# A change to a kernel

A Trainium2 kernel in raw Bass. Each change is traced through the code before it is run; then its result is given, and at the end why.

## The inputs

From the reference program:

~~~python
D_MODEL = 1024
BATCH = 1
SEQ = 512
DEPTH = 1
GRID_W = 64
CTX_LEN = 256
N_MIXERS = 4
EPS = 1e-6
N_MOD = 6
FNET_GROUPS = 4
FNET_GROUP_DIM = D_MODEL // FNET_GROUPS
NA_HEADS = 16
NA_HEAD_DIM = D_MODEL // NA_HEADS
NA_WIN_ROWS = 8
NA_WIN_COLS = 16
SG_CHUNK = 128
SG_GROUPS = 4
SG_DIM = D_MODEL
SG_GROUP_DIM = SG_DIM // SG_GROUPS
ATT_HEADS = 16
ATT_KV_HEADS = 4
ATT_GROUP = ATT_HEADS // ATT_KV_HEADS
ATT_HEAD_DIM = D_MODEL // ATT_HEADS
ATT_Q_BLOCK = 128
ROPE_THETA = 10000.0
FFN_DIM = 2816
FFN_CONV = 3
MIX_WIDTH = D_MODEL
RWKV_WIDTH = MIX_WIDTH // 2
POOL_WIDTH = MIX_WIDTH - RWKV_WIDTH
HEAD_SIZE = 64
N_HEADS = RWKV_WIDTH // HEAD_SIZE
D_DECAY_LORA = max(32, int(round(1.8 * RWKV_WIDTH ** 0.5 / 32)) * 32)
D_AAA_LORA = max(32, int(round(1.8 * RWKV_WIDTH ** 0.5 / 32)) * 32)
D_GATE_LORA = max(32, int(round(0.6 * RWKV_WIDTH ** 0.8 / 32)) * 32)
POOL_WINDOWS = (2, 4, 8, 16)
N_POOL_GROUPS = len(POOL_WINDOWS)
RWKV_COLS = sum(SPLIT_SIZES[:6])
def setup_inputs(seed=0):
    out = dict(first_inputs(seed))
    for name, value in second_inputs(seed + 1).items():
        if name != "x":
            out[name + "_2"] = value
    return out
def setup_inputs(seed=0):
    import zlib
    import numpy as np
    out = dict(_drawn_inputs(seed))
    spreads = {}
    factors = {'b_mod': 4.217,
     'g_norm_mix': 8.0,
     'g_norm_ffn': 7.515,
     'b_ffn_conv': 38.191,
     'w_lora_up_2': 7.835,
     'a0_2': 4.908,
     'ln_b_2': 8.0,
     'k_k_2': 3.08}
    for name, (base, spread) in spreads.items():
        noise = np.random.default_rng([zlib.crc32(name.encode()), seed]).standard_normal(out[name].shape)
        drawn = base * np.exp(spread * noise) if base else spread * noise
        out[name] = jnp.asarray(drawn.astype(out[name].dtype))
    for name, factor in factors.items():
        out[name] = (out[name] * factor).astype(out[name].dtype)
    return out
~~~

## The kernel

This version passes the check below. Parts that the changes do not touch are left out, as marked.

~~~python
from contextlib import ExitStack
import numpy as np
import concourse.bass as bass
from concourse import mybir
P = 128
T = 512
D = 1024
KT = D // P
F = 2816
FT = F // P
TT_ = T // P
FG = 256
# ... lines 13 to 30 left out
NSYS = 2 * NCP
IN_ORDER = [("wa", 0), ("gx", 0), ("k", 0), ("k", 1), ("k", 2), ("k", 3), ("v", 0), ("v", 1), ("r", 0), ("r", 1), ("pool", 0), ("r", 2),
            ("r", 3), ("v", 2), ("v", 3), ("pool", 1), ("pool", 2), ("pool", 3)]
IN_FIRST = {"wa": 1536, "gx": 1600, "k": 512, "r": 0, "v": 1024, "pool": 1696}
IN_STARTS = [IN_FIRST[name] + P * p for name, p in IN_ORDER]
IN_SHIFTED = [unit for unit in IN_ORDER if unit[0] != "pool"]
NRW = len(IN_SHIFTED)
IN_STARTS_RW = [IN_FIRST[name] + P * p for name, p in IN_SHIFTED]
U_DFT = 0
U_FNET = 1
U_UP0 = U_FNET + KT
U_DN0 = U_UP0 + 2 * FT
U_UP1 = U_DN0 + FT
U_DN1 = U_UP1 + 2 * FT
U_IN = U_DN1 + FT
U_OUT = U_IN + len(IN_STARTS)
U_UP2 = U_OUT + KT
U_DN2 = U_UP2 + 2 * FT
NU = U_DN2 + FT
RING = 4
AHEAD = 3
LOW_PARTS = 4
# ... lines 53 to 58 stand in the diff
F_POOL = 4
X0_POOL = 4
VEC = {}
NVEC = 0
for _name, _n in (("c", KT), ("b_mod", 6 * KT), ("g_mix", KT), ("g_ffn", KT), ("conv", 3 * FT), ("b_conv", FT),
                  ("g_ffn1", KT), ("g_in", KT), ("mu", len(IN_STARTS_RW)), ("w0", PAIRS), ("a0", PAIRS),
                  ("k_k", PAIRS), ("k_a", PAIRS), ("r_k", PAIRS), ("ln_w", PAIRS), ("ln_b", PAIRS),
                  ("pool_scale", len(WINDOWS)), ("g_ffn2", KT), ("g_mid", KT), ("g_last", KT), ("eps", 1), ("gn_eps", 1)):
    VEC[_name] = NVEC
    NVEC += _n
NCONST = 3 * P + len(WINDOWS) * PADW
NMASK = 2 * P
def seq_bank(m):
    return m % 7
ACC_BANK = 4
DC_BANK = 3
def high_turn(t):
    return t + 1 + (t > 1) + (t > 2)
def chan_bank(t):
    return (t + 1) % 7
def fnet_bank(m):
    return (2, 3, 6, 0, 1)[m % 5]
# ... lines 81 to 84 left out
STATS = ("f0", "mid", "f1", "x2", "f2")
# ... lines 86 to 88 left out
    last, turns, res = {}, {}, []
# ... lines 90 to 99 left out
        last[n] = i
# ... lines 101 to 103 left out
        self.bank, self.AA, self.MBR, self.MK, self.G1, self.BT, self.KT, self.VT = bank, AA, MBR, MK, G1, BT, KT, VT
        self.GH, self.MT, self.TT, self.X, self.S, self.RP = GH, MT, TT, X, S, RP
# ... lines 106 to 142 left out
def build(nc, a_vec, a_const, a_mask, a_x, a_xt, a_cs, a_wmod, a_w, a_lora, a_pool, out):
# ... lines 144 to 146 left out
    MUL, ADD, SUB, MAX = ALU.mult, ALU.add, ALU.subtract, ALU.max
    with ExitStack() as ctx:
# ... lines 149 to 163 left out
        xT = view("xT", [P, KT, T], o_x)
# ... lines 165 to 181 left out
        ident, ones, bones = const[:, 0:P], const[:, P:2 * P], const[:, 2 * P:3 * P]
# ... lines 183 to 186 left out
        def v(name, i=0, n=1):
            return vec[:, VEC[name] + i:VEC[name] + i + n]
# ... lines 189 to 227 left out
        o_tb = o_misc + 4 * 4 * T
        def tiles(name, first, n=1):
            return view(name, [P, n, T], o_hid + 4 * T * first)
        rAR = view("rAR", [P, 2, PAIRS, T], o_hid)
        rA, rR = rAR[:, 0, :, :], rAR[:, 1, :, :]
        rB, rK = tiles("rB", 8, 4), tiles("rK", 12, 4)
        rV, rBonus, rG = tiles("rV", 16, 4), tiles("rBonus", 20, 4), tiles("rG", 24, 4)
        pooled = tiles("pooled", 28, 4)
        pk = [tiles(f"pk{p}", n)[:, 0, :] for p, n in enumerate((32, 33, 30, 31))]
        sq = [t[:, 0, :] for t in (tiles("sq0", 34), tiles("sq1", 35), tiles("sq2", 18), tiles("sq3", 19))]
        rt, rkt = tiles("rt", 36, 2), tiles("rkt", 38, 2)
        wa, gx, scan_mask = tiles("wa", 39), tiles("gx", 40), tiles("scan_mask", 41)
        pads = view("pads", [P, 2, T + 4], o_misc + 4 * (T + PADW))
        lora = view("lora", [P, 2, RW], o_acc)
        g_lora = view("g_lora", [P, RW], o_tb)
        w_pool = view("w_pool", [P, len(WINDOWS), P], o_tb + 4 * T)
        pool_b = view("pool_b", [P, PADW + T], o_sums + 1280)
        pool_c = view("pool_c", [P, PADW + T], o_misc)
        pchunk = fresh("pchunk", [P, PAIRS, NCH])
        norms = fresh("norms", [P, PAIRS, NSYS])
        one_minus_mu = small[:, 0:NRW]
# ... lines 249 to 254 stand in the diff
        tri_m = view("tri_m", [P, SB, SB], o_hid + 32 * t4)
        tri_x = view("tri_x", [P, SB, SB], o_hid + 34 * t4)
        tri_p = view("tri_p", [P, SB * SB // 4], o_tb)
        off = view("off", [P, PAIRS * NSYS, SB], o_acc)
        cent = sumsq[:, P:2 * P]
        def half_set(n, **places):
            def w(name, shape):
                return view(f"{name}{n}", shape, places[name])
            return Buffers(
                bank=4 * n, AA=w("AA", [P, 4 * NCP, HS]), MBR=w("MBR", [P, 2, NCP, CH]), MK=w("MK", [P, 2, 2, NCP, CH]),
                G1=w("G1", [P, NCP, 2, P]), BT=w("BT", [P, T]), KT=w("KT", [P, T]), VT=w("VT", [P, T]), GH=w("GH", [P, 2, NSYS, HS]),
                MT=w("MT", [P, NCH, P]), TT=w("TT", [P, NSYS, CH]), X=w("X", [P, NSYS, CH]), S=w("S", [P, NCH, HS]), RP=w("RP", [P, T]))
        sets = [half_set(0, AA=o_act, MBR=o_act + 2 * t4, MK=o_act + 3 * t4, G1=o_act + 5 * t4, BT=o_act + 7 * t4, KT=o_act + 8 * t4, VT=o_act + 9 * t4,
                         GH=o_act + 10 * t4, MT=o_act + 12 * t4, RP=o_act + 14 * t4, TT=o_hid + 36 * t4, X=o_hid + 38 * t4, S=o_hid + 40 * t4),
                half_set(1, AA=o_whi + 6 * t4, G1=o_whi + 2 * t4, MBR=o_whi, VT=o_whi + t4, MT=o_whi + 4 * t4, MK=o_wlo, GH=o_wlo + 2 * t4,
                         RP=o_wlo + 4 * t4, BT=o_wlo + 6 * t4, KT=o_wlo + 7 * t4, TT=o_hid + 37 * t4, X=o_hid + 39 * t4, S=o_hid + 41 * t4)]
        masks = sumsq[:, 0:2 * CH].rearrange("p (k t) -> p k t", t=CH)
        def triangle_block(copy, p, e):
            r = slice(e * SB, (e + 1) * SB)
            copy(sets[p % 2].TT[r, :, e % 2 * SB:(e % 2 + 1) * SB].rearrange("q (h c) t -> q h c t", h=2), systems_of(tri_t, p)[r]).then_inc(sem("tri_blocks"), 1)
        def over_chunks(tile, n):
            return tile.unsqueeze(1).unsqueeze(1).to_broadcast([tile.shape[0], 2, n, tile.shape[1]])
        ps = ctx.enter_context(nc.psum_tensor("ps", [P, 8, T], f32))
        sems = {}
        def sem(name):
            if name not in sems:
                sems[name] = ctx.enter_context(nc.semaphore(name))
            return sems[name]
        raw_full = [sem(f"raw_full{i}") for i in range(RING)]
        wm_full = [sem(f"wm_full{i}") for i in range(15)]
        wm_place = wm_places()
        def wm_buf(n):
            tensor, first = [x for x in ((wm_ring, 0), (wm_early, 3), (wm_mid, 7), (wm_mid2, 13), (wm_late, 15)) if x[1] <= n][-1]
            return tensor[:, n - first, :]
        mod_accs = {SH1: (mod_acc, None), SC1: (mod_acc2, None), GT1: (mod_acc, SH1), SH2: (mod_acc3, None), SC2: (mod_acc, GT1), GT2: (mod_acc3, SH2)}
        def acc_of(vv):
            return mod_accs[vv][0][:, :]
        def running_sum(vv):
            return ps[:, ACC_BANK:ACC_BANK + 2, :].rearrange("p b t -> p (b t)") if vv in (GT1, SH2, SC2) else acc_of(vv)
        hi_done, lo_done = sem("hi_done"), sem("lo_done")
        unit_used = sem("unit_used")
        tensor_step, vector_step, scalar_step, pool_step = ([sem(f"{e}_step{i}") for i in range(2)] for e in ("tensor", "vector", "scalar", "pool"))
        v_chain, a_chain = sem("v_chain"), sem("a_chain")
        block = ctx.enter_context(nc.Block())
        def step_waits(eng, p):
            def on(sems_, steps):
                return lambda name: eng.wait_ge(sems_[p % 2], at(steps, p, name))
            return on(tensor_step, PE_STEPS), on(vector_step, VE_STEPS), on(scalar_step, AC_STEPS), lambda name: eng.wait_ge(pool_step[p % 2], pool_at(p, name))
        def ffn_sems(s):
            names = ["down_tile", "x_new", "nx_sq", "nx_sum"]
# ... lines 305 to 310 stand in the diff
            for t in range(TT_):
                sp.dma_start(x_tok[:, t, :], a_x[t * P:(t + 1) * P, :]).then_inc(sem(f"loaded_x{t}"), 16)
                sp.dma_start(cs_raw[:, t, 0:NSIN + 1], a_cs[:, t, 0:NSIN + 1]).then_inc(sem(f"loaded_cs{t}"), 16)
                sp.dma_start(cs_raw[:, t, NSIN + 1:NY], a_cs[:, t, NCOS + 1:NCOS + NSIN]).then_inc(sem(f"loaded_cs{t}"), 16)
            def load_unit(u):
                if u >= RING:
                    sp.wait_ge(lo_done, u - RING + 1)
                sp.dma_start(raw[:, u % RING, :], a_w[u]).then_inc(raw_full[u % RING], 16)
            def load_wm(i):
                n, flag, _, before = wm_place[i]
                if before == BY_COLUMN:
                    sp.wait_ge(sem("mod_mm"), mod_turn(SH1))
                elif before is not None:
                    sp.wait_ge(sem("wm_used"), sums_through(before))
                sp.dma_start(wm_buf(n), a_wmod[MOD_ORDER[i // KT] * KT + i % KT]).then_inc(wm_full[flag], 16)
            for i in range(2 * KT):
                load_wm(i)
                if i == 3:
                    sp.dma_start(const[:, :], a_const).then_inc(sem("loaded_once"), 16)
                if i == 6:
                    load_unit(0)
            for u in range(1, RING):
                load_unit(u)
            u = RING
            for i in range(2 * KT, 5 * KT):
                if i == 2 * KT:
                    sp.wait_ge(sem("seq_mm"), KT)
                load_wm(i)
                if i == 3 * KT - 1:
                    sp.wait_ge(sem("wm_used"), sums_through(2 * KT - 3))
                    sp.dma_start(xT[:, :, :], a_xt).then_inc(sem("loaded_once"), 16)
# ... lines 342 to 345 left out
            def load_through(first, last):
# ... lines 347 to 351 left out
                if turns > 1:
                    with sp.Fori(0, turns) as i:
                        for j in range(RING):
                            sp.wait_ge(lo_done, i * RING + (n + j - RING + 1))
                            sp.dma_start(raw[:, j, :], a_w[bass.ds(i * RING + (n + j), 1)].rearrange("a p n -> p (a n)")).then_inc(raw_full[j], 16)
                    n += turns * RING
                while n < last:
                    load_unit(n)
                    n += 1
            sp.wait_ge(sem("chan_mm"), KT + 1)
            for i in range(5 * KT, 5 * KT + 4):
                load_wm(i)
            load_through(u, U_UP0 + 7)
            for i in range(5 * KT + 4, 6 * KT - 1):
                load_wm(i)
            load_through(U_UP0 + 7, U_UP0 + 11)
            load_wm(6 * KT - 1)
            load_through(U_UP0 + 11, U_UP0 + 20)
            sp.wait_ge(sem("mod_mm"), 6)
            sp.dma_start(lora[:, :, :], a_lora[:, 0:2, :]).then_inc(sem("loaded_lora"), 16)
            sp.dma_start(g_lora[:, :], a_lora[:, 2, :]).then_inc(sem("loaded_lora"), 16)
            sp.dma_start(w_pool[:, :, :], a_pool).then_inc(sem("loaded_lora"), 16)
            load_through(U_UP0 + 20, U_IN + 6)
            sp.wait_ge(sem("stat"), turn_of("f1"))
            for o in range(2):
                q = slice(o * CH, (o + 1) * CH)
# ... lines 378 to 387 stand in the diff
                pool.wait_ge(hi_done, u + 1)
                for q in range(LOW_PARTS):
                    c = slice(q * D // LOW_PARTS, (q + 1) * D // LOW_PARTS)
                    ins = nc.gpsimd.tensor_tensor(w_lo[:, slot, c], raw[:, slot, c], w_hi[:, slot, c].bitcast(f32), SUB)
                    ins.then_inc(lo_done if q == LOW_PARTS - 1 else sem("lo_part"), 1)
            def low_through(first, last):
                n = first
                while n % RING and n < last:
                    low(n, n % RING)
                    n += 1
                turns = (last - n) // RING
                if turns > 1:
                    with pool.Fori(0, turns) as i:
                        for j in range(RING):
                            low(i * RING + (n + j), j)
                    n += turns * RING
                while n < last:
                    low(n, n % RING)
                    n += 1
            def sum_squares(stage, u):
                s, done = ffn_sems(stage), stage * FT
                for m in range(1, KT - stage):
# ... lines 410 to 412 left out
                    if m > 1:
                        pool.wait_ge(s["nx_sum"], m - 1)
                    nc.gpsimd.tensor_tensor(sumsq[:, :], sq_buf[:, 0, :] if m == 1 else sumsq[:, :], sq_buf[:, m, :], ADD).then_inc(s["nx_sum"], 1)
# ... lines 416 to 475 left out
            nc.gpsimd.tensor_tensor(cent, cent, ident, ADD).then_inc(sem("centre"), 1)
# ... lines 477 to 502 left out
            def second_factor(p):
# ... lines 504 to 508 left out
                for e in (0, 2):
                    r = slice(e * SB, (e + 1) * SB)
# ... lines 511 to 528 left out
            for b_ in (pool_b, pool_c):
                n_chain[0] += 1
                nc.gpsimd.memset(b_[:, 0:PADW], 0.0).then_inc(sem("pool_chain"), 1)
                pool.wait_ge(sem("pool_chain"), n_chain[0])
            for g in range(len(WINDOWS)):
                pooling(g, WINDOWS[g])
            second_factor(2)
            second_factor(3)
            gated(0)
            gated(1)
            gated(2)
            out_low("N")
            out_low("RO")
            out_low("RO")
            gated(3)
            out_low("Y")
            low_through(u_next, NU)
            f2 = ffn_sems(2)
            for h in range(2):
                x = slice(h * HALF, (h + 1) * HALF)
                for m in range(1, KT - h):
                    pool.wait_ge(f2["nx_sq"], h * KT + m + 1)
# ... lines 551 to 556 stand in the diff
                act.wait_ge(s, n)
            def high(u, slot, turn, first=False):
                act.wait_ge(raw_full[slot], 16 * (turn + 1))
                if not first:
                    act.wait_ge(unit_used, u - RING + 1)
                nc.scalar.activation(w_hi[:, slot, :], raw[:, slot, :], ACT.Copy).then_inc(hi_done, 1)
            def high_n(u):
                if u < NU:
                    high(u, u % RING, u // RING, u < RING)
            n_chain = [0]
            def chain(ins):
                n_chain[0] += 1
                ins.then_inc(a_chain, 1)
                act.wait_ge(a_chain, n_chain[0])
            after(sem("loaded_vec"), 16)
            nc.scalar.activation(c_silu, v("c", 0, KT), ACT.Silu).then_inc(sem("c_silu"), 1)
            nc.scalar.activation(small[:, 48:49], v("eps"), ACT.Sqrt)
            for t in range(TT_):
                after(sem(f"loaded_x{t}"), 16)
                chain(nc.scalar.activation(junk[:, :], x_tok[:, t, :], ACT.Square, accum_out=x_ss[:, t:t + 1]))
                nc.scalar.activation(x_ss[:, t:t + 1], x_ss[:, t:t + 1], ACT.Sqrt, bias=v("eps"), scale=1.0 / D).then_inc(sem("x_sd"), 1)
                nc.scalar.activation(xn_hi[:, t * D:(t + 1) * D], x_tok[:, t, :], ACT.Copy).then_inc(sem("in_hi"), 1)
                after(sem(f"loaded_cs{t}"), 32)
                after(sem("x_rstd"), t + 1)
                nc.scalar.activation(cs_hi[:, t * NY:(t + 1) * NY], cs_raw[:, t, :], ACT.Copy, scale=x_ss[:, t:t + 1]).then_inc(sem("in_hi"), 1)
            high_n(0)
            after(sem("cs_lo"), TT_)
            def y_out(m):
                after(sem("seq_mm"), m + 1)
                nc.scalar.activation(y_raw[:, m, :], ps[:, seq_bank(m), :], ACT.Copy).then_inc(sem("y_raw"), 1)
            def y_high(m):
                after(sem("y_raw"), m + 1)
                nc.scalar.activation(y_hi[:, m * NY + 1:(m + 1) * NY], y_raw[:, m, 1:NY], ACT.Copy, scale=gain[:, m:m + 1]).then_inc(sem("y_hi"), 1)
            def q_out(t):
# ... lines 591 to 593 left out
                nc.scalar.activation(q_buf[:, t % 4, :], ps[:, chan_bank(t), NSIN:T], ACT.Copy).then_inc(sem("q_new"), 1)
            def f_high(t):
                after(sem("f_new"), t + 1)
                nc.scalar.activation(act_hi[:, t, 1:T], f_buf[:, t, 1:T], ACT.Copy).then_inc(sem("f_hi"), 1)
            for m in range(KT - 1):
                y_out(m)
# ... lines 600 to 602 left out
            y_out(KT - 1)
# ... lines 604 to 613 left out
            nc.scalar.activation(dc_column(y_hi), y_dc, ACT.Copy).then_inc(sem("f_hi"), 1)
# ... lines 615 to 617 left out
            nc.scalar.activation(dc_tiles(act_hi), dc_products(), ACT.Copy).then_inc(sem("f_hi"), 1)
# ... lines 619 to 624 left out
            def squares(s_new, s_sq, m, dst, ready=None):
# ... lines 626 to 628 left out
                nc.scalar.activation(dst, xT[:, m, :], ACT.Square).then_inc(s_sq, 1)
# ... lines 630 to 637 left out
            def root(which):
                after(sem("stat"), turn_of(which))
                nc.scalar.activation(rstd[:, :], ps[:, 6, :], ACT.Sqrt, bias=v("eps"), scale=1.0 / D).then_inc(sem("sd"), 1)
            high_n(U_UP0 + AHEAD)
            after(sem("y_stat"), 1)
            nc.scalar.activation(norms[:, 0, 0:TT_], ps[:, 2, 0:TT_], ACT.Sqrt, bias=v("eps"), scale=1.0 / D).then_inc(sem("y_sd"), 1)
            after(sem("y_inv"), 1)
            nc.scalar.activation(x0_wide[:, :, :], norms[:, 0, 0:TT_].unsqueeze(2).to_broadcast([P, TT_, P]), ACT.Copy).then_inc(sem("y_wide"), 1)
# ... lines 646 to 648 left out
            def ffn(stage, u_up, u_dn):
                s, done = ffn_sems(stage), stage * FT
                def up_pair(i, first):
                    for q in range(2):
# ... lines 653 to 657 left out
                        if stage == 0:
# ... lines 659 to 661 left out
                            nc.scalar.activation(g_buf[:, q, :], ps[:, 2 * q, :], ACT.Identity, bias=b_conv(j), scale=tap(1, j)).then_inc(s["c1"], 1)
# ... lines 663 to 665 left out
                        nc.scalar.activation(hid_hi[:, bass.ds(j * T, T)], g_buf[:, q, :], ACT.Copy).then_inc(s["hid_hi"], 1)
# ... lines 667 to 675 left out
            def next_input(s, m, g):
                if m == KT - 1:
                    high_n(U_IN + 1)
                after(s["x_new"], m + 1)
                nc.scalar.activation(act_hi[:, m, :], xT[:, m, :], ACT.Copy, scale=v(g, m)).then_inc(s["nx_hi"], 1)
                nc.scalar.activation(sq_buf[:, m, :], xT[:, m, :], ACT.Square).then_inc(s["nx_sq"], 1)
# ... lines 682 to 687 left out
            for m in range(KT):
                if m == KT - 1:
                    high_n(U_UP1 + 1)
                after(s0["x_new"], m + 1)
                nc.scalar.activation(act_hi[:, m, :], xT[:, m, :], ACT.Copy, scale=g_both[:, m:m + 1]).then_inc(s0["nx_hi"], 1)
                nc.scalar.activation(sq_buf[:, m, :], xT[:, m, :], ACT.Square).then_inc(s0["nx_sq"], 1)
# ... lines 694 to 696 left out
            nc.scalar.activation(sumsq[:, :], ps[:, 6, :], ACT.Sqrt, bias=v("eps"), scale=1.0 / D).then_inc(sem("sd"), 1)
# ... lines 698 to 704 left out
            def own_share(name, p, dst):
# ... lines 706 to 711 left out
                nc.scalar.activation(dst, pads[:, i % 2, 1:T + 1], ACT.Copy, scale=one_minus_mu[:, i:i + 1]).then_inc(sem("in_part"), 1)
# ... lines 713 to 719 left out
            def key_gain(p):
                after(sem("za_read"), p + 1)
                nc.scalar.activation(rBonus[:, p, :], rB[:, p, :], ACT.Identity, bias=one_minus_ka[:, p:p + 1], scale=v("k_a", p)).then_inc(sem("key_gain"), 1)
            def exponentials(p):
                after(sem("cs_ready"), p + 1)
                chain(nc.scalar.activation(pchunk[:, p, :], rR[:, p, CH - 1:T:CH], ACT.Exp, scale=-KAPPA))
                nc.scalar.activation(rK[:, p, :], rR[:, p, :], ACT.Exp, scale=KAPPA)
                nc.scalar.activation(rA[:, p, :], rA[:, p, :], ACT.Exp, scale=-KAPPA).then_inc(sem("exps"), 1)
                nc.scalar.activation(rR[:, p, :], rR[:, p, :], ACT.Exp, scale=-KAPPA).then_inc(sem("exps"), 1)
            def key_square(p):
                in_new("k", p)
                nc.scalar.activation(sq[p], pk[p], ACT.Square, scale=v("k_k", p)).then_inc(sem("sq_ready"), 1)
# ... lines 732 to 734 left out
            def widen(p):
                after(sem("nr_inv"), 1)
                nc.scalar.activation(sq[p].rearrange("q (s k) -> q s k", k=HS), norms[:, p, :].unsqueeze(2).to_broadcast([P, NSYS, HS]), ACT.Copy).then_inc(sem("nr_wide"), 1)
            def gate_out(p):
                after(sem("g_mm"), p + 1)
                nc.scalar.activation(rG[:, p, :], ps[:, 6 + p % 2, :], ACT.Copy).then_inc(sem("g_read"), 1)
            def tri_out(pp):
                after(sem("tri_mm"), 2 * pp + 2)
                src = ps[:, 4 + 2 * pp:6 + 2 * pp, :].rearrange("q h (n t) -> q h n t", t=CH)
                dst = slice(pp * 2 * NSYS, (pp + 1) * 2 * NSYS)
                for e in range(4):
                    r = slice(e * SB, (e + 1) * SB)
                    ins = nc.scalar.activation(tri_g[r, dst, :].rearrange("q (h n) t -> q h n t", h=2), src[r, :, :, e % 2 * SB:(e % 2 + 1) * SB], ACT.Copy)
                ins.then_inc(sem("tri_left"), 1)
            def tri_off(pp):
                src = ps[:, 4 + 2 * pp:6 + 2 * pp, :].rearrange("q h (n t) -> q h n t", t=CH)
                dst = slice(pp * 2 * NSYS, (pp + 1) * 2 * NSYS)
                for e in range(2):
                    r = slice(e * CH, e * CH + SB)
                    for x in range(2):
                        q = slice(crossed(x, e) * CH, crossed(x, e) * CH + SB)
                        ins = nc.scalar.activation(off[r, dst, :].rearrange("q (h n x) t -> q h n x t", h=2, x=2)[:, :, :, x, :],
                                                   src[q, :, :, SB:CH].rearrange("q h (n x) t -> q h n x t", x=2)[:, :, :, x, :], ACT.Copy)
# ... lines 758 to 815 left out
            def pair(p):
# ... lines 817 to 822 left out
                def copy(name, dst, bank, *pattern, **sizes):
                    pe_did(name)
                    src = ps[:, b.bank + bank, :]
                    did(name, nc.scalar.activation(dst, src.rearrange(*pattern, **sizes) if pattern else src, ACT.Copy))
                return pe_did, ve_did, b, did, copy
            def front(p):
# ... lines 829 to 838 left out
                did("AVa", nc.scalar.activation(b.AA[:, 2 * NCP:3 * NCP, :], ps[:, b.bank + 2, 0:HALF].rearrange("q (s k) -> q s k", k=HS), ACT.Copy))
                yield
                pe_did("G1")
                did("G1a", nc.scalar.activation(b.G1[:, 0:2, :, :], ps[:, b.bank, :].rearrange("q (c h t) -> q c h t", c=2, h=2), ACT.Copy))
# ... lines 843 to 846 left out
                did("Wa", nc.scalar.activation(b.W[:, 0:2, :, :], ps[:, b.bank + 2, :].rearrange("q (c h t) -> q c h t", c=2, h=2), ACT.Copy))
                yield
                pe_did("GH")
                did("GHa", nc.scalar.activation(b.GH[:, :, 0:4, :], ps[:, b.bank, :].rearrange("q (s g k) -> q g s k", s=4, g=2), ACT.Copy))
            def back(p):
                pe_did, ve_did, b, did, copy = pair(p)
                def state(c):
                    pe_did("N" if c == 0 else f"S{c}")
                    o = c // 2 * HS
                    did(f"S{c}", nc.scalar.activation(b.S[:, c, :], ps[:, b.bank + 2 + c % 2, o:o + HS], ACT.Copy, scale=pchunk[:, p, c:c + 1]))
# ... lines 857 to 865 left out
                for name, o in (("sq1", 1), ("sq", 0)):
# ... lines 867 to 870 left out
                    did(name, nc.scalar.activation(rK[:, p, :].rearrange("q (c o t) -> q o c t", o=2, t=CH)[:, o, :, :],
                                                   ps[:, b.bank + o, HALF:].rearrange("q (c t) -> q c t", t=CH), ACT.Square))
                yield
                pe_did("var")
                did("sd", nc.scalar.activation(norms[:, p, :], ps[:, b.bank + 2, 0:NSYS], ACT.Sqrt, bias=v("gn_eps"), scale=1.0 / HS))
                yield
                ve_did("inv")
                did("wide", nc.scalar.activation(rK[:, p, :].rearrange("q (s k) -> q s k", k=HS), norms[:, p, :].unsqueeze(2).to_broadcast([P, NSYS, HS]), ACT.Copy))
            def mix_hi(p):
                nc.scalar.activation(act_hi[:, p, :], rG[:, p, :], ACT.Copy).then_inc(sem("mix_hi"), 1)
            def pool_hi(g):
                after(sem("pool_mm"), g + 1)
                nc.scalar.activation(act_hi[:, PAIRS + g, :], ps[:, g, :], ACT.Copy, scale=v("pool_scale", g)).then_inc(sem("pool_hi"), 1)
# ... lines 884 to 914 left out
            def x2_high(m):
                after(sem("act_free"), m + 1)
                after(sem("x2_new"), m + 1)
                nc.scalar.activation(act_hi[:, m, :], xT[:, m, :], ACT.Copy, scale=v("g_ffn2", m)).then_inc(sem("x2_hi"), 1)
# ... lines 919 to 921 left out
                x2_square(m)
            for m in range(KT):
                if m == 2:
                    high_n(U_OUT + KT - 1 + AHEAD)
                x2_high(m)
            x2_square(KT - 1)
            root("x2")
            ffn(2, U_UP2, U_DN2)
            s2 = ffn_sems(2)
            def y_root(h):
                after(sem("y_stat"), h + 2)
                nc.scalar.activation(norms[:, h, 0:2], ps[:, 0, 0:2], ACT.Sqrt, bias=v("eps"), scale=1.0 / D).then_inc(sem("y_sd"), 1)
            def y_widen(h):
                after(sem("y_inv"), h + 2)
                nc.scalar.activation(y_wide[:, h, :, :], norms[:, h, 0:2].unsqueeze(2).to_broadcast([P, 2, P]), ACT.Copy).then_inc(sem("y_wide"), 1)
            after(s2["silu"], 3 * FT)
            nc.scalar.activation(norms[:, 0, 0:1], v("eps"), ACT.Sqrt)
            for h in range(2):
                x = slice(h * HALF, (h + 1) * HALF)
                for m in range(KT):
                    after(s2["x_new"], h * KT + m + 1)
                    nc.scalar.activation(sq_buf[:, m, x], xT[:, m, x], ACT.Square).then_inc(s2["nx_sq"], 1)
# ... lines 944 to 951 stand in the diff
            count = {}
            def chain(ins, name=None):
                s = v_chain if name is None else sem(name)
                count[name] = count.get(name, 0) + 1
                ins.then_inc(s, 1)
                ve.wait_ge(s, count[name])
            def tt(o, a, b, op, name=None):
                chain(nc.vector.tensor_tensor(o, a, b, op), name)
            def stt(o, a, s, b, op0, op1, name=None):
                chain(nc.vector.scalar_tensor_tensor(o, a, s, b, op0, op1), name)
            def tsc(o, a, s1, s2, op0, op1, name=None):
                chain(nc.vector.tensor_scalar(o, a, s1, s2, op0, op1), name)
            def x_inverse(t):
                after(sem("x_sd"), t + 1)
                chain(nc.vector.reciprocal(x_ss[:, t:t + 1], x_ss[:, t:t + 1]), "x_rstd")
            def x_low(t):
                x = slice(t * D, (t + 1) * D)
                after(sem("in_hi"), 2 * t + 1)
                tt(xn_lo[:, x], x_tok[:, t, :], xn_hi[:, x].bitcast(f32), SUB)
            def cs_low(t):
                x = slice(t * NY, (t + 1) * NY)
                after(sem("in_hi"), 2 * t + 2)
# ... lines 974 to 1055 left out
            for m in range(KT):
                after(unit_used, U_FNET + m + 1)
                stt(xT[:, m, :], ps[:, fnet_bank(m), :], mod(GT1, m), xT[:, m, :], MUL, ADD, "x0_new")
# ... lines 1059 to 1077 left out
            after(sem("y_bc"), 1)
            for m in range(KT):
                stt(t_buf[:, m % 2, :], xT[:, m, :], gain2[:, m:m + 1], ps[:, 6, :], MUL, MUL, "t_new")
# ... lines 1081 to 1083 left out
            def ffn(stage, u_up):
# ... lines 1085 to 1121 left out
                if stage == 1:
                    ve.wait_ge(sem("sd"), turn_of("f0"))
                    chain(nc.vector.reciprocal(sumsq[:, :], sumsq[:, :]))
                    for m in range(KT):
                        stt(xT[:, m, :], xT[:, m, :], v("g_mid", m), sumsq[:, :], MUL, MUL)
# ... lines 1127 to 1129 left out
            def next_x(stage, scale, g):
                s, f = ffn_sems(stage), f"f{stage}_"
                gains = g_both if stage == 0 else None if g is None else v(g, 0, KT)
                def low(m):
                    after(s["nx_hi"], m + 1)
                    stt(act_lo[:, m, :], xT[:, m, :], gains[:, m:m + 1], act_hi[:, m, :].bitcast(f32), MUL, SUB, f + "nx_lo")
                def add_square(m):
                    after(s["nx_sq"], m + 1)
                    tt(sumsq[:, :], sumsq[:, :], sq_buf[:, m, :], ADD, f + "nx_sum")
                for m in range(KT):
                    after(s["down_tile"], m + 1)
                    stt(xT[:, m, :], ps[:, m, :], mod(GT2, m) if scale is None else scale, xT[:, m, :], MUL, ADD, f + "x_new")
# ... lines 1142 to 1145 left out
                if gains is None:
                    add_square(KT - 1)
                    inverse("f2", f + "rstd")
# ... lines 1149 to 1151 left out
                if stage == 1:
                    after(s["nx_sum"], KT - 2)
# ... lines 1154 to 1283 left out
            def pair(p):
# ... lines 1285 to 1292 left out
                def by_half(k, first):
                    return ps[:, b.bank + k:b.bank + k + 2, first:first + HALF].rearrange("q o (c t) -> q o c t", t=CH)
                return pe_did, ac_did, b, did, bank, by_half
            def front(p):
# ... lines 1297 to 1307 left out
                did("AVb", nc.vector.tensor_copy(b.AA[:, 3 * NCP:4 * NCP, :], ps[:, b.bank + 3, 0:HALF].rearrange("q (s k) -> q s k", k=HS)))
# ... lines 1309 to 1326 left out
            def back(p):
                pe_did, ac_did, b, did, bank, by_half = pair(p)
                heads = [(slice(h * HS, (h + 1) * HS)) for h in range(2)]
                pe_did("MT")
                after(sem("cleared"), cleared_through(f"MT{p % 2}"))
                for r in heads:
                    ins = nc.vector.tensor_tensor(b.MT[r, :, r].rearrange("q (c o) t -> q o c t", o=2), by_half(0, 0)[r], over_chunks(ident[r, r], NCP), ADD)
# ... lines 1334 to 1342 left out
                for name, o in (("y0", 0), ("y", 1)):
# ... lines 1344 to 1347 left out
                    did(name, nc.vector.tensor_copy(y.rearrange("q (c o t) -> q o c t", o=2, t=CH)[:, o, :, :], bank(o)[:, HALF:].rearrange("q (c t) -> q c t", t=CH)))
# ... lines 1349 to 1373 left out
            def x2_new(m):
                after(unit_used, U_OUT + m + 1)
                tt(xT[:, m, :], ps[:, m % 4, :], xT[:, m, :], ADD, "x2_new")
# ... lines 1377 to 1379 left out
            def x2_low(m):
                after(sem("x2_hi"), m + 1)
                stt(act_lo[:, m, :], xT[:, m, :], v("g_ffn2", m), act_hi[:, m, :].bitcast(f32), MUL, SUB, "x2_lo")
# ... lines 1383 to 1393 left out
            s2 = ffn_sems(2)
            def x_out(h, m):
                x = slice(h * HALF, (h + 1) * HALF)
                after(s2["down_tile"], h * KT + m + 1)
                nc.vector.scalar_tensor_tensor(xT[:, m, x], ps[:, m, x], 0.5, xT[:, m, x], MUL, ADD).then_inc(s2["x_new"], 1)
            def y_inverse(h):
                after(sem("y_sd"), h + 2)
                nc.vector.reciprocal(norms[:, h, 0:2], norms[:, h, 0:2]).then_inc(sem("y_inv"), 1)
            def y_tile(h, m):
                x = slice(h * HALF, (h + 1) * HALF)
                after(sem("y_bc"), h + 2)
                after(s2["x_new"], h * KT + m + 1)
                nc.vector.scalar_tensor_tensor(act_out[:, m, x], xT[:, m, x], v("g_last", m), ps[:, 1 + h, 0:HALF], MUL, MUL).then_inc(sem("y_out"), 1)
            for m in range(KT):
                x_out(0, m)
            n = 0
            for m in range(KT):
                x_out(1, m)
                if m == Y_ROOT - 1:
                    y_inverse(0)
                if m >= Y_WIDE and m < KT - 1:
                    y_tile(0, n)
                    y_tile(0, n + 1)
                    n += 2
# ... lines 1418 to 1424 stand in the diff
            after = pe.wait_ge
            def three(o, wh, wl, xh, xl, start, stop, **check):
                nc.tensor.matmul(o, wh, xh, start=start, stop=False, **check)
                nc.tensor.matmul(o, wh, xl, start=False, stop=False, **check)
                return nc.tensor.matmul(o, wl, xh, start=False, stop=stop, **check)
            def blk(slot, b):
                return w_hi[:, slot, b * P:(b + 1) * P], w_lo[:, slot, b * P:(b + 1) * P]
            def keep_busy(bank, n):
                for _ in range(n):
                    nc.tensor.matmul(ps[:, bank, 0:3 * P], ones, const[:, 0:3 * P], start=True, stop=True)
            def mod_column(vv, m):
                if m == 0:
                    after(sem("wm_used"), sums_through(KT * mod_turn(vv) - 1))
                    if mod_turn(vv) > 1:
                        after(sem("mod_read"), mod_turn(vv) - 1)
                width = P if vv in MOD_COLUMN else 1
                o = mod_place(vv) + m
                last = nc.tensor.matmul(ps[:, 7, o:o + width], acc_of(vv)[:, m * P:(m + 1) * P], ones[:, 0:width], start=True, stop=True)
                if m == KT - 1:
                    last.then_inc(sem("mod_mm"), 1)
            def mod_columns(vv):
                for m in range(KT):
                    mod_column(vv, m)
            def seq(m, k):
                w = slice(k * D + m * P, k * D + (m + 1) * P)
                x = slice(k * NY, (k + 1) * NY)
# ... lines 1451 to 1465 left out
            for t in range(KT):
# ... lines 1467 to 1471 left out
                for f, c0 in ((0, 1), (1, NSIN)):
                    for kk in range(2):
                        x = slice((2 * g + kk) * NY + c0, (2 * g + kk) * NY + c0 + NSIN)
# ... lines 1475 to 1484 left out
            for mm in range(2):
                for kk in range(2):
                    x = slice(kk, KT, 2)
# ... lines 1488 to 1526 left out
            after(sem("y_wide"), 1)
            for t in range(TT_):
                last = nc.tensor.transpose(ps[:, 6, t * P:(t + 1) * P], x0_wide[:, t, :], ident)
            last.then_inc(sem("y_bc"), 1)
            keep_busy(ACC_BANK, 3)
            def ffn(stage, u_up, u_dn, ready, mid, owed=None):
# ... lines 1533 to 1585 left out
                for kt in range(1, 4):
                    down(kt, u_dn + kt, (u_dn + kt) % RING, slice(kt * T, (kt + 1) * T), False, False)
# ... lines 1588 to 1591 left out
                for kt in range(4 * turns, FT - LAST_KT):
                    down(kt, u_dn + kt, (u_dn + kt) % RING, slice(kt * T, (kt + 1) * T), False, False)
# ... lines 1594 to 1597 left out
                def tile(m, kt):
                    x = slice(kt * T, (kt + 1) * T)
# ... lines 1600 to 1606 left out
            def part(u, kt, m, h, stop):
                x = slice(kt * T + h * HALF, kt * T + (h + 1) * HALF)
                return three(ps[:, m, h * HALF:(h + 1) * HALF], *blk(u % RING, m), hid_hi[:, x], hid_lo[:, x], False, stop, skip_group_check=h == 1)
            def last_tiles(s, u_dn):
                after(s["hid_lo"], 3 * FT)
                for kt in range(FT - LAST_KT, FT - 2):
                    after(lo_done, u_dn + kt + 1)
                    for m in range(KT):
                        part(u_dn + kt, kt, m, 0, False)
                for m in range(KT):
                    for kt in (FT - 2, FT - 1):
                        if m == 0:
                            after(lo_done, u_dn + kt + 1)
                        last = part(u_dn + kt, kt, m, 0, kt == FT - 1)
                    last.then_inc(s["down_tile"], 1)
                for m in range(KT):
                    after(s["x_new"], m + 1)
                    for kt in range(FT - LAST_KT, FT):
                        last = part(u_dn + kt, kt, m, 1, kt == FT - 1)
                    last.then_inc(s["down_tile"], 1)
                    if m == Y_ROOT - 1:
                        after(s["nx_sum"], KT - 1)
                        after(s["x_new"], KT + 1)
                        y_stat([sumsq[:, 0:HALF]])
                    if m == Y_WIDE - 1:
                        after(s["x_new"], KT + 2)
                        y_spread(0)
# ... lines 1634 to 1640 stand in the diff
                    for i, sums in enumerate(parts):
                        last = nc.tensor.matmul(ps[:, 0, t:t + 1], sums[:, t * P:(t + 1) * P], ones[:, 0:1], start=i == 0, stop=i == len(parts) - 1)
                last.then_inc(sem("y_stat"), 1)
            def y_spread(h):
                after(sem("y_wide"), h + 2)
# ... lines 1646 to 1651 stand in the diff
                after(s0["x_new"], KT)
                stat(s0["nx_sum"], KT - 1)
                stat(sem("mid_sum"), KT - 1, 7, mid_sq[:, :])
            ffn(1, U_UP1, U_DN1, tile_by_tile(s0["nx_lo"]), mid_stats, given_back(s0["down_tile"], LAST_KT))
            def decay_product(p):
                b = 4 + 2 * (p % 2)
                cols = slice(p * P, (p + 1) * P)
                after(sem("wa_ready"), 1)
                after(sem("loaded_lora"), 48)
                if p >= 2:
                    after(sem("za_read"), p - 1)
                for k in range(2):
                    r = slice(k * SB, (k + 1) * SB)
                    last = nc.tensor.matmul(ps[:, b + k, :], lora[r, k, cols], wa[r, 0, :], start=True, stop=True)
                last.then_inc(sem("za_mm"), 1)
            def gate_product(p):
                after(sem("g_in"), 1)
                after(sem("za_read"), PAIRS)
                if p > 1:
                    after(sem("g_read"), p - 1)
                nc.tensor.matmul(ps[:, 6 + p % 2, :], g_lora[:, p * P:(p + 1) * P], gx[:, 0, :], start=True, stop=True).then_inc(sem("g_mm"), 1)
            def key_sums(pp):
# ... lines 1674 to 1679 left out
            def key_scale(p):
# ... lines 1681 to 1683 left out
                for t in range(TT_):
                    last = nc.tensor.transpose(ps[:, 4 + p, t * P:(t + 1) * P], sq[p][:, t * P:(t + 1) * P], ident)
                last.then_inc(sem("bc_mm"), 1)
            def triangle_grams(p):
                b = 4 + 2 * (p // 2)
                after(sem("removed"), 2 * (p // 2) + 2)
                for c in range(NCP):
                    for odd in range(2):
                        for h in range(2):
                            r, cols = slice(h * HS, (h + 1) * HS), slice(c * P + odd * CH, c * P + (odd + 1) * CH)
# ... lines 1694 to 1751 left out
            halves = [slice(o * CH, (o + 1) * CH) for o in range(2)]
            heads = [slice(h * HS, (h + 1) * HS) for h in range(2)]
            CHUNKS = [(c, o, slice(c * P + o * CH, c * P + (o + 1) * CH)) for c in range(NCP) for o in range(2)]
            def front(p):
                ve_did, ac_did, po_did, b, did, bank, solved, tok = pair(p)
                def token_major(name, src, k):
                    for c in range(NCP):
                        cols = slice(c * P, (c + 1) * P)
                        last = nc.tensor.transpose(bank(k)[:, cols], src[:, p, cols], ident)
# ... lines 1761 to 1769 left out
                for c in range(NCP):
                    cols = slice(c * P, (c + 1) * P)
# ... lines 1772 to 1776 left out
                for c in range(NCP):
                    cols = slice(c * P, (c + 1) * P)
                    if c % 2 == 0:
                        last = nc.tensor.transpose(bank(1)[:, cols], rA[:, p, cols], ident)
                    else:
                        for o in range(2):
                            first = c * P + o * CH
                            last = nc.tensor.matmul(bank(1)[halves[crossed(c, o)], cols], rA[:, p, first:first + CH], ident, start=True, stop=True)
# ... lines 1785 to 1846 left out
            def back(p):
# ... lines 1848 to 1872 left out
                for c in range(NCP):
                    for lhs, rhs, first in ((lambda o, h: solved(1, c, o, h), lambda o, h: b.MBR[halves[o], h, c, :], True), (lambda o, h: tok(b.VT, c, halves[o], h), lambda o, h: b.MK[halves[o], 1, h, c, :], False)):
                        for o, q in enumerate(halves):
                            for h, r in enumerate(heads):
                                last = nc.tensor.matmul(ps[r, b.bank + o, HALF + c * CH:HALF + (c + 1) * CH], lhs(o, h), rhs(o, h), start=first and c == 0, stop=not first, skip_group_check=c > 0)
# ... lines 1878 to 1885 left out
                for n in range(2 * (NCH - 1)):
                    h, c = Y_ORDER[n]
                    r = heads[h]
                    o = HALF + c // 2 * CH
# ... lines 1890 to 1898 left out
                for t in range(TT_):
                    last = nc.tensor.transpose(bank(3)[:, t * P:(t + 1) * P], rK[:, p, t * P:(t + 1) * P], ident)
# ... lines 1901 to 1999 left out
~~~

## The check

Each version is built for the chip and then run in the instruction-level simulator with its race detector on. The run must end, and the outputs must be finite and agree with the reference within bounds. A version can fail by a data race, a semaphore race, a deadlock, NaN or inf, wrong values, a read of memory that it has not written, or a refusal by the build. The simulator fills memory that was never written with NaN and refuses most reads of bytes that still belong to an earlier tile. The race detector takes semaphore waits and drains, with what follows from them, as order. Queue order serves between TensorE's matmuls and transposes, except in the row-tile case below; on another engine it does not order a compute instruction's write after an earlier compute instruction's read, whatever the distance. It also counts as data races, when nothing orders them, two engines on one PSUM bank and 32-partition quadrant, reads included; two matmuls from different row tiles of one tiling mode into one bank and quadrant; and two Pool instructions in which different Q7 cores both read or both write the same 16 partitions, the cores being counted from each operand's start partition. A wait on an engine's compute instruction covers its earlier compute instructions. Most reads of SBUF or PSUM bytes last written under another tensor's name are refused, padding included.

## Change 1, to the kernel above

~~~diff
--- before.py
+++ after.py
@@ -53,6 +53,7 @@
 HALF = T // 2
 LAST_KT = 3
 Y_ROOT, Y_WIDE = 3, 5
+Y_POOL = KT - 2
 SQ_LAG = 3
 SUMS_BEHIND = (0, 0, 2, 0, 3, 5, 3, 0)
 UNITS_BEHIND = {23: 1, 27: 1, 29: 1, 31: 1, 33: 1, 34: 1, 36: 1, 38: 1}
@@ -249,6 +250,7 @@
         assert place[0] <= nc.sbuf_usable_end, (place[0], nc.sbuf_usable_end)
         act_out = view("act_out", [P, KT, T], o_act)
         y_wide = view("y_wide", [P, 2, 2, P], o_hid + 4 * 9 * T)
+        y_row = y_wide[:, 0, :, :].rearrange("p a t -> p (a t)")
         t4 = 4 * T
         tri_g = view("tri_g", [P, PAIRS * NSYS, SB], o_hid + 42 * t4)
         tri_t = view("tri_t", [P, PAIRS * NSYS, SB], o_hid + 42 * t4)
@@ -305,6 +307,9 @@
             names += ["c1", "c2"] if s == 0 else ["val_read"]
             names += ["nx_hi", "nx_lo"] if s < 2 else ["rstd"]
             return {n: sem(f"f{s}_{n}") for n in names} | {n: sem(f"f_{n}") for n in ("act_in", "silu", "hid", "hid_hi", "hid_lo")}
+        def stored_pair(m, h):
+            x = slice(h * HALF, (h + 1) * HALF)
+            return out[m * P:(m + 2) * P, x].rearrange("(a p) t -> p a t", a=2), act_out[:, m:m + 2, x]
         @block.sync
         def _(sp):
             sp.dma_start(vec[:, :], a_vec).then_inc(sem("loaded_vec"), 16)
@@ -378,10 +383,10 @@
                 sp.dma_start(masks[q], a_mask[q, P:P + NMASK].rearrange("p (k t) -> p k t", t=P)[:, :, q]).then_inc(sem("loaded_masks"), 16)
             load_through(U_IN + 6, NU)
             for h in range(2):
-                for m in range(KT):
-                    sp.wait_ge(sem("y_out"), h * KT + m + 1)
-                    sp.dma_start(out[m * P:(m + 1) * P, h * HALF:(h + 1) * HALF], act_out[:, m, h * HALF:(h + 1) * HALF]).then_inc(sem("stored"), 16)
-            sp.wait_ge(sem("stored"), 16 * 2 * KT)
+                for m in range(0, KT if h == 0 else Y_POOL, 2):
+                    sp.wait_ge(sem("y_out"), h * KT + m + 2)
+                    sp.dma_start(*stored_pair(m, h)).then_inc(sem("stored"), 16)
+            sp.wait_ge(sem("stored"), 16 * KT)
         @block.gpsimd
         def _(pool):
             def low(u, slot):
@@ -551,6 +556,9 @@
                     if m > 1:
                         pool.wait_ge(f2["nx_sum"], h * (KT - 1) + m - 1)
                     nc.gpsimd.tensor_tensor(sumsq[:, x], sq_buf[:, 0, x] if m == 1 else sumsq[:, x], sq_buf[:, m, x], ADD).then_inc(f2["nx_sum"], 1)
+            pool.wait_ge(sem("y_row"), KT - Y_POOL + 1)
+            for m in range(Y_POOL, KT):
+                nc.gpsimd.tensor_tensor(act_out[:, m, HALF:T], act_out[:, m, HALF:T], y_row, MUL).then_inc(f2["nx_sum"], 1)
         @block.scalar
         def _(act):
             def after(s, n):
@@ -944,8 +952,14 @@
                     if h and m == Y_ROOT - 1:
                         y_root(0)
                         y_widen(0)
+            for m in range(Y_POOL, KT):
+                nc.scalar.activation(act_out[:, m, HALF:T], xT[:, m, HALF:T], ACT.Copy, scale=v("g_last", m)).then_inc(sem("y_row"), 1)
             y_root(1)
             y_widen(1)
+            after(sem("y_bc"), 4)
+            nc.scalar.activation(y_row, ps[:, 3, 0:HALF], ACT.Copy).then_inc(sem("y_row"), 1)
+            after(s2["nx_sum"], 2 * KT - 3 + KT - Y_POOL)
+            act.dma_start(*stored_pair(Y_POOL, 1)).then_inc(sem("stored"), 16)
         @block.vector
         def _(ve):
             after = ve.wait_ge
@@ -1418,7 +1432,7 @@
             for m in range(n, KT):
                 y_tile(0, m)
             y_inverse(1)
-            for m in range(KT):
+            for m in range(Y_POOL):
                 y_tile(1, m)
         @block.tensor
         def _(pe):
@@ -1634,7 +1648,7 @@
                 after(s["nx_sum"], 2 * KT - 3)
                 after(s["nx_sq"], 2 * KT)
                 y_stat([sumsq[:, HALF:T], sq_buf[:, KT - 1, HALF:T]])
-                after(s["x_new"], KT + 3)
+                after(s["x_new"], KT + 4)
                 y_spread(1)
             def y_stat(parts):
                 for t in range(2):
@@ -1646,6 +1660,10 @@
                 for t in range(2):
                     last = nc.tensor.transpose(ps[:, 1 + h, t * P:(t + 1) * P], y_wide[:, h, t, :], ident)
                 last.then_inc(sem("y_bc"), 1)
+                if h:
+                    for t in range(2):
+                        last = nc.tensor.transpose(ps[:, 3, t * P:(t + 1) * P], y_wide[:, h, t, :], ident)
+                    last.then_inc(sem("y_bc"), 1)
             ffn(0, U_UP0, U_DN0, tile_by_tile(sem("a_lo")), lambda: mod_columns(GT2))
             s0, s1, s2 = (ffn_sems(i) for i in range(3))
             def mid_stats():
~~~

### Trace

1. Hunks, with KT = 8, HALF = 256, T = 512.
- Adds `Y_POOL` = 6.
- Adds `y_row`, the h = 0 part of `y_wide`, 256 floats per partition.
- Adds `stored_pair(m, h)`: two row tiles of `out` against `act_out[:, m:m + 2, x]`.
- Sync: stores in pairs, h = 1 only up to tile 5; final `stored` wait 16 * KT.
- Pool: waits `y_row` >= 3, multiplies `act_out[:, 6:8, HALF:T]` by `y_row`, increments `f2["nx_sum"]`.
- Scalar: writes `act_out[:, 6:8, HALF:T]`, copies bank 3 into `y_row` after `y_bc` >= 4, stores pair (6, 1).
- Vector: `y_tile(1, m)` for m = 0..5 only.
- Tensor: wait before `y_spread(1)` becomes `x_new` >= KT + 4.
- Tensor: `y_spread(1)` also transposes into bank 3 and increments `y_bc` again.

2. Count of `nx_sum` in stage 2. The Pool loop is `for m in range(1, KT - h)`. For h = 0, m = 1..7 gives values 1..7. For h = 1, m = 1..6 gives values 8..13. The passing TensorE wait `after(s["nx_sum"], 2 * KT - 3)` is 13, which agrees with 13 as the final value. The inner wait `h * (KT - 1) + m - 1` gives 8 for h = 1, m = 2, also in agreement.

3. The new Pool increments. The multiply for m = 6 raises `nx_sum` to 14, and the one for m = 7 raises it to 15. The Scalar wait is `2 * KT - 3 + KT - Y_POOL` = 13 + 2 = 15. So the store waits for both multiplies and can be met. The data side of the store of pair (6, 1) is closed by that line.

4. Can the TensorE wait for 13 be met by a new increment? The multiplies follow `pool.wait_ge(sem("y_row"), 3)`. The third `y_row` increment follows `y_bc` >= 4, which TensorE produces after its wait for 13. The new increments are therefore ordered after that wait. Pool's own waits on `nx_sum` (last value 12) stand earlier in its stream, before the `y_row` wait.

5. Count of `y_bc`. The x0 stage gives 1 (`last.then_inc(sem("y_bc"), 1)` after the bank 6 transposes). `y_spread(0)` gives 2, `y_spread(1)` gives 3, and the new bank 3 transposes give 4. `y_tile(1, m)` waits `h + 2` = 3 and reads `ps[:, 2, 0:HALF]`. The Scalar copy waits 4 and reads `ps[:, 3, 0:HALF]`. All increments come from TensorE matmuls, which the Trainium skill (TensorE: Matmul & The Clock Gate) states complete in program order, so value 3 always means bank 2 is done.

6. Bank 3 writers and readers. Its last earlier reader is `x_out(1, 3)`, reading `ps[:, 3, x]`. Vector issues `x_out(0, 0..7)` as `x_new` 1..8 and `x_out(1, m)` as 9 + m, so `x_out(1, 3)` is 12 = KT + 4. The changed wait `after(s["x_new"], KT + 4)` is that number. The old KT + 3 = 11 covered bank 2, and 12 covers it too. The last matmul into bank 3 is `part(..., m = 3, h = 1)`, earlier on the TensorE queue with the full array.

7. Does any other engine touch bank 3 while Scalar reads it? Vector in this phase reads banks 1 and 2 in `y_tile`, and banks 4..7 in later `x_out` calls. Scalar `y_root(1)` reads bank 0. TensorE writes bank 3 while Vector reads bank 2, which is a different bank. The Trainium skill (PSUM — Partial Sum Buffer) counts collisions per bank and quadrant, so no pair collides.

8. Overwriting `y_wide[:, 0]` through `y_row`. The earlier writer is Scalar `y_widen(0)`; the readers are the transposes of `y_spread(0)`. These precede the value 4 increment on TensorE, and a wait covers that engine's earlier instructions, so `y_bc` >= 4 orders the read before the write. `y_spread(0)` itself waited on `y_wide` >= 2, so the earlier write is ordered too. The bank 3 transposes read `y_wide[:, 1]`, which `y_row` does not overlap. Pool reads `y_row` under the name `y_wide`, which Scalar has just written.

9. Scalar writes to `act_out[:, 6:8, HALF:T]`. The input `xT[:, m, HALF:T]` is covered by the loop above: `after(s2["x_new"], h * KT + m + 1)` reaches 16 at h = 1, m = 7. The destination lies at `o_act`, where earlier views live: the `sets[0]` buffers at `o_act` + 12..16 * t4 and possibly `act_hi`. `x_new` 16 follows `down_tile` 16, the last down matmul, so all TensorE reads of stage 2 inputs and all earlier Vector work are ordered before. The Pool reader of `sq_buf[:, m, HALF:T]` is not covered by that wait. The placement of `sq_buf` is in the lines left out. The printed Vector code writes `act_out[:, m, 0:HALF]` after `y_bc` >= 2, which covers only `nx_sum` 7. If `sq_buf` shared `act_out` tile for tile, the new write would race with Pool's read of tile 6 and TensorE's read of tile 7; the printed lines show no such overlap.

10. Count of `y_row`. Two Scalar scale copies give 1 and 2, and the bank 3 copy gives 3. Pool waits `KT - Y_POOL + 1` = 3, the total. Both multiplies see finished inputs. The two Pool instructions touch different tiles, all operands start at partition 0, and each core keeps its own 16 partitions. All Pool operands are in SBUF. The value is x times `g_last` times the inverse root, as in `y_tile`.

11. Count of `y_out`. Vector gives 8 for h = 0 and 6 for h = 1, total 14. For h = 0 the loop m = 5, 6 writes tiles 0..3 and `range(n, KT)` writes 4..7, in order. Sync waits 2, 4, 6, 8 for pairs 0, 2, 4, 6, then 10, 12, 14 for pairs 0, 2, 4 of h = 1. Each value names the second tile of the pair, and 14 is reached.

12. Count of `stored`. Four plus three Sync stores plus one Scalar store make 8, each 16, total 128 = 16 * KT. Only the full total is waited on, so partial counts do not matter. The increments come from two queues, and the single wait needs all of them.

13. Shapes and coverage. `out[m * P:(m + 2) * P, x]` rearranged is [128, 2, 256], and `act_out[:, m:m + 2, x]` is [128, 2, 256], with the partition in dim 0. Row a * P + p maps to tile m + a. Pairs cover tiles 0..7 in both halves once each. The Trainium skill (DMA: Bandwidth & Descriptors) allows a plain DMA from the ACT queue.

14. Cycles. Scalar: `y_root(1)` needs `y_stat` 3, which needs `nx_sum` 13 and `nx_sq` 16, both independent of `y_row`. `y_widen(1)` needs Vector `y_inverse(1)`, which follows the h = 0 tiles but no `y_tile(1, m)`. `y_spread(1)` needs `y_wide` 3, then Scalar copies, Pool multiplies, Scalar stores. The chain runs forward with no loop.

15. Weighing. All semaphore counts agree and every new PSUM access is ordered. The riskiest printed access is the transpose into bank 3, closed by `after(s["x_new"], KT + 4)`. The remaining risk is the early Scalar write to `act_out`, closed for TensorE and Vector by the `x_new` wait of 16, with the `sq_buf` placement unseen. The forecast is a pass.

Verdict before the run: it passes the check (chance of passing: 70 in 100).

### Result

The version passed the check. It also gave the right result on a Trainium2 chip.

## Why change 1 passed

A near version failed with a data race:

~~~text
PsumBankConflict: PSUM bank conflict (core 0): DVE READ(ps) and the earlier Activation READ(ps) both use PSUM bank 2, partitions 0-31, and nothing orders them: the earlier instruction is Activation instruction #706 and engine DVE is only synchronized with Activation instructions through #705.
Prior Instruction I-2240 : ACT Activation wait:S[y_bc]>=3 out=[dt.float32@y_wide_112_set:[[512, 128], [1, 256]]] in=[dt.float32@ps_set+1024:[[4096, 128], [1, 256]], 0, 1, 0] func=ActivationFunctionType.Copy  update:S[y_row]++1
[cut]
~~~

From that version to this one:

~~~diff
--- before.py
+++ after.py
@@ -957,6 +957,6 @@
             y_root(1)
             y_widen(1)
-            after(sem("y_bc"), 3)
-            nc.scalar.activation(y_row, ps[:, 2, 0:HALF], ACT.Copy).then_inc(sem("y_row"), 1)
+            after(sem("y_bc"), 4)
+            nc.scalar.activation(y_row, ps[:, 3, 0:HALF], ACT.Copy).then_inc(sem("y_row"), 1)
             after(s2["nx_sum"], 2 * KT - 3 + KT - Y_POOL)
             act.dma_start(*stored_pair(Y_POOL, 1)).then_inc(sem("stored"), 16)
@@ -1649,5 +1649,5 @@
                 after(s["nx_sq"], 2 * KT)
                 y_stat([sumsq[:, HALF:T], sq_buf[:, KT - 1, HALF:T]])
-                after(s["x_new"], KT + 3)
+                after(s["x_new"], KT + 4)
                 y_spread(1)
             def y_stat(parts):
@@ -1661,4 +1661,8 @@
                     last = nc.tensor.transpose(ps[:, 1 + h, t * P:(t + 1) * P], y_wide[:, h, t, :], ident)
                 last.then_inc(sem("y_bc"), 1)
+                if h:
+                    for t in range(2):
+                        last = nc.tensor.transpose(ps[:, 3, t * P:(t + 1) * P], y_wide[:, h, t, :], ident)
+                    last.then_inc(sem("y_bc"), 1)
             ffn(0, U_UP0, U_DN0, tile_by_tile(sem("a_lo")), lambda: mod_columns(GT2))
             s0, s1, s2 = (ffn_sems(i) for i in range(3))
~~~

The easiest place to break was the Scalar copy of the spread inverse root into `y_row`. Vector's `y_tile(1, m)` reads `ps[:, 1 + h, 0:HALF]`, bank 2, after `y_bc` >= 3. In the near version Scalar read `ps[:, 2, 0:HALF]` after the same value 3, with no wait between the two engines. The message names that pair: DVE READ and Activation READ on bank 2, partitions 0-31, prior instruction I-2240 with `wait:S[y_bc]>=3`. The deciding rule stands in the check and in the Trainium skill (PSUM — Partial Sum Buffer): two engines on one bank and quadrant collide, reads against reads included, and colliding readers mostly get wrong data. Message and skill agree.

The kernel before the change also read bank 2 in `y_tile(1, m)`, safely, because Vector was its one reader in that phase. This version restores that: the `if h:` block transposes `y_wide[:, h, t, :]` a second time into bank 3, raises `y_bc` to 4, and Scalar waits for 4 and reads `ps[:, 3, 0:HALF]`. The new write to bank 3 must follow Vector's `x_out(1, 3)`, which raises `x_new` to 8 + 4 = 12; `after(s["x_new"], KT + 4)` is that wait. The version with bank 3 but KT + 3 was not run; by the printed code its bank 3 write would be ordered too, because `after(s["nx_sq"], 2 * KT)` earlier in `last_tiles` already follows Scalar's wait for `x_new` 16.

The trace in hindsight. The forecast was right. Step 7 decided it: bank 3 is separate from the bank Vector reads. Step 6's `x_new` 12 does free bank 3, but the wait for `nx_sq` 16 had already ordered that. Two side remarks are false. Step 7 speaks of later `x_out` calls on banks 4..7, but `y_bc` 4 depends on `y_inverse(1)`, which follows every `x_out` call on Vector, so none is left when Scalar reads bank 3. Step 9 names `sets[0]` buffers at `o_act` + 12..16 * t4, but `act_out` ends at `o_act` + 8 * t4; its tiles 6 and 7 lie over `G1` (from 5 * t4) and `BT` (at 7 * t4). Neither slip changes the forecast. Counts recheck: `nx_sum` 13 then 15, `y_bc` 4, `y_row` 3, `y_out` 14, `stored` 128. Step 9 rested on left-out lines: the placement of `sq_buf` and `act_hi` against `act_out`. The pass with the race detector on settles that doubt for the check: the early Scalar write to `act_out[:, 6:8, HALF:T]` raised no race. Step 6 took the last TensorE write to bank 3 from the printed `part` calls, with the rest of `ffn` left out.

To carry over. When a change adds a second engine as reader of a PSUM result, check whether another engine reads the same bank and quadrant unordered, since two reads collide too. If the result is duplicated into another bank, recount the wait that frees that bank from its last reader.
